# A change to a kernel

A Trainium2 kernel in Tile. Each change is traced through the code before it is run; then its result is given, and at the end why.

## The inputs

From the reference program:

~~~python
D_MODEL = 1024
BATCH = 1
SEQ = 512
DEPTH = 1
RET_HEADS = 4
RET_V_DIM = D_MODEL // 2 // RET_HEADS
RET_QK_DIM = RET_V_DIM // 2
RET_CHUNK = 128
ATT_HEAD_DIM = 64
ATT_HEADS = D_MODEL // 2 // ATT_HEAD_DIM
DILATED_CONFIGS = ((128, 1), (512, 4), (2048, 16))
N_EXPERTS = 16
EC_CAPACITY_FACTOR = 2
D_FF_EXPERT = 2048
RET_QK_W = RET_HEADS * RET_QK_DIM
RET_V_W = RET_HEADS * RET_V_DIM
ATT_W = ATT_HEADS * ATT_HEAD_DIM
MIX_WIDTH = RET_V_W + ATT_W
IN_PROJ_WIDTH = 2 * RET_QK_W + 2 * RET_V_W + 3 * ATT_W
RMS_EPS = 1e-6
GN_EPS = 1e-5
MASK_VALUE = -1e30
kernel_name = "hybrid_retention_dilated_attn_ec_moe"
_drawn_inputs = setup_inputs
def setup_inputs(seed: int = 0) -> dict:
    key = jax.random.key(seed)
    ks = jax.random.split(key, 20)
    f32 = jnp.float32
    D, F, E = D_MODEL, D_FF_EXPERT, N_EXPERTS
    nrm = lambda k, shape, s: jax.random.normal(k, shape, f32) * s
    base_logit = jnp.log(2.0 ** (5.0 + jnp.arange(RET_HEADS, dtype=f32)) - 1.0)
    return {
        "x": nrm(ks[0], (BATCH, SEQ, D), 1.0),
        "c": nrm(ks[1], (BATCH, D), 1.0),
        "w_ada": nrm(ks[2], (DEPTH, D, 6 * D), 0.5 * D ** -0.5),
        "b_ada": nrm(ks[3], (DEPTH, 6 * D), 0.01),
        "g_pre_mix": 1.0 + nrm(ks[4], (DEPTH, D), 0.01),
        "g_post_mix": 1.0 + nrm(ks[5], (DEPTH, D), 0.01),
        "g_pre_ffn": 1.0 + nrm(ks[6], (DEPTH, D), 0.01),
        "g_post_ffn": 1.0 + nrm(ks[7], (DEPTH, D), 0.01),
        "w_in": nrm(ks[8], (DEPTH, D, IN_PROJ_WIDTH), D ** -0.5),
        "ret_decay_fwd": base_logit[None] + nrm(ks[9], (DEPTH, RET_HEADS), 0.1),
        "ret_decay_bwd": base_logit[None] + nrm(ks[10], (DEPTH, RET_HEADS), 0.1),
        "w_out": nrm(ks[11], (DEPTH, MIX_WIDTH, D), MIX_WIDTH ** -0.5),
        "w_router": nrm(ks[12], (DEPTH, D, E), D ** -0.5),
        "w_gate_e": nrm(ks[13], (DEPTH, E, D, F), D ** -0.5),
        "w_up_e": nrm(ks[14], (DEPTH, E, D, F), D ** -0.5),
        "w_down_e": nrm(ks[15], (DEPTH, E, F, D), F ** -0.5),
    }
def setup_inputs(seed=0):
    import zlib
    import numpy as np
    out = dict(_drawn_inputs(seed))
    spreads = {}
    factors = {'g_pre_mix': 4.082, 'g_post_mix': 3.37, 'g_post_ffn': 8.0}
    for name, (base, spread) in spreads.items():
        noise = np.random.default_rng([zlib.crc32(name.encode()), seed]).standard_normal(out[name].shape)
        drawn = base * np.exp(spread * noise) if base else spread * noise
        out[name] = __import__('jax').numpy.asarray(drawn.astype(out[name].dtype))
    for name, factor in factors.items():
        out[name] = (out[name] * factor).astype(out[name].dtype)
    return out
~~~

## The kernel

This version passes the check below. Parts that the changes do not touch are left out, as marked.

~~~python
from contextlib import ExitStack
import numpy as np
import concourse.bass as bass
import concourse.tile as tile
from concourse import mybir
from concourse.masks import make_identity
from concourse._compat import with_exitstack
F32 = mybir.dt.float32
BF16 = mybir.dt.bfloat16
F32R = mybir.dt.float32r
AF = mybir.ActivationFunctionType
ALU = mybir.AluOpType
AX = mybir.AxisListType
P = 128
S = 512
NT = S // P
D = 1024
KC = D // P
AH = 8
DH = 64
E = 16
CAP = 64
RMS_EPS = 1e-6
GN_EPS = 1e-5
XW = 896
BIG = 1e30
C_C, C_B, C_GPM, C_GQM, C_GPF, C_GQF = 0, 8, 56, 64, 72, 80
NCOL = 88
M_SHM, M_SCM, M_GM, M_SHF, M_SCF, M_GF = range(6)
RQ, RK, RV, RG, AQ, AK, AV = 0, 256, 512, 1024, 1536, 2048, 2560
N_A, N_B, N_R, N_C = 2, 5, 4, 2
WARM = 18
KEEP = (30, 3)
@with_exitstack
def layer(ctx, tc, x, c, w_ada, b_ada, g_pre_mix, g_post_mix, g_pre_ffn, g_post_ffn,
          w_in, dec_f, dec_b, w_out, w_router, w_gate, w_up, w_down,
          delta_c, abias_c, iota_c, out):
    nc = tc.nc
    PSUM = bass.MemoryType.PSUM
    def pool(stack, name, bufs=1, **kw):
        return stack.enter_context(tc.tile_pool(name=name, bufs=bufs, reuse_waits="tile", **kw))
    x_t = x.rearrange("(t p) d -> p t d", p=P)
    out_t = out.rearrange("(t p) d -> p t d", p=P)
    const = pool(ctx, "const")
    ring_a = pool(ctx, "ring_a", N_A)
    yx_pool = pool(ctx, "yx")
    ident = const.tile([P, P], F32, name="ident")
    make_identity(nc, ident)
    ones = const.tile([P, 2], F32, name="ones")
    nc.vector.memset(ones, 1.0)
    ones_r = const.tile([P, 2], F32R, name="ones_r")
    nc.vector.tensor_copy(ones_r, ones)
    mhalf = const.tile([P, 1], F32, name="mhalf")
    nc.vector.memset(mhalf, -0.5)
    iota = const.tile([P, CAP], F32, name="iota")
    nc.scalar.dma_start(iota, iota_c.partition_broadcast(P))
    wr = const.tile([P, KC, E], F32, name="wr")
    nc.scalar.dma_start(wr, w_router.rearrange("(k p) e -> p k e", p=P))
    col = const.tile([P, NCOL], F32, name="col")
    sc = const.tile([P, KC], F32, name="sc")
    mod = const.tile([P, 48], F32, name="mod")
    yx = yx_pool.tile([P, 4096], F32, name="yx")
    yT = yx.rearrange("p (k s) -> p k s", k=KC)
    x1 = yx.rearrange("p (t d) -> p t d", t=NT)
    def rsqrt(pl, ss, n, eps, name, width=1):
        v = pl.tile([P, width], F32, name=name + "v")
        nc.vector.tensor_scalar(v, ss, 1.0 / n, eps, ALU.mult, ALU.add)
        r = pl.tile([P, width], F32, name=name)
        nc.gpsimd.tensor_tensor(r, v, mhalf[:, 0:1].to_broadcast([P, width]), ALU.pow)
        return r
    def rows_of(dst, o, bank):
        for n in range(2):
            b = bank()
            for j in range(4):
                cj = o + 4 * n + j
                nc.tensor.matmul(b[:, P * j:P * j + P], lhsT=mod[:, cj:cj + 1].to_broadcast([P, P]), rhs=ident, start=True, stop=True)
            nc.scalar.copy(dst[:, 512 * n:512 * n + 512], b)
    def mm3(o, l, r, start, stop):
        nc.tensor.matmul(o, lhsT=l[0], rhs=r[0], start=start, stop=False)
        nc.tensor.matmul(o, lhsT=l[0], rhs=r[1], start=False, stop=False)
        nc.tensor.matmul(o, lhsT=l[1], rhs=r[0], start=False, stop=stop)
    def split(hi, lo, src):
        nc.scalar.copy(hi, src)
        nc.vector.tensor_tensor(lo, src, hi, ALU.subtract)
    cp, cm, cq = ExitStack(), ExitStack(), ExitStack()
# ... lines 86 to 88 left out
    hparts_of = [[ring_h.tile([P, 4, S], F32R, name="w") for _ in range(2)] for _ in range(2)]
# ... lines 90 to 94 left out
    xT = pa.tile([P, KC, S], F32, name="xT")
# ... lines 96 to 100 left out
    selm = pb.tile([P, 2], F32, name="selm")
    nc.gpsimd.memset(selm, 0.0)
    for m in range(2):
        nc.gpsimd.memset(selm[64 * m:64 * m + 1, m:m + 1], 1.0)
        nc.gpsimd.memset(selm[64 * m + 32:64 * m + 33, m:m + 1], 1.0)
    BLOCKS = ((0, 1), (1, 1), (2, 2), (4, 2), (6, 2))
    slots = {}
    def load_block(i):
# ... lines 109 to 111 left out
        for m in range(2):
            w = ring_x.tile([P, KC, n], F32, name="w")
            c0 = 1024 * m + P * k0
            nc.sync.dma_start(w, w_ada[:, c0:c0 + n].rearrange("(k p) n -> p k n", p=P))
            ws.append(w)
        w = ring_x.tile([P, nk, 768], F32, name="w")
        rws = slice(P * k0, P * (k0 + nk))
        for o, a, n in ((0, AV, 512), (512, AQ, 128), (640, AK, 128)):
            nc.sync.dma_start(w[:, :, o:o + n], w_in[rws, a:a + n].rearrange("(k p) n -> p k n", p=P))
        slots[i] = (ws, w)
    rows = px.tile([NCOL, P], F32, name="rows")
    nc.sync.dma_start(rows[C_C:C_C + KC], c.rearrange("(k p) -> k p", p=P))
    xs = px.tile([P, NT, D], F32, name="xs")
    for t in range(NT):
        nc.sync.dma_start(xs[:, t], x_t[:, t])
    load_block(0)
    for o, v in ((C_B, b_ada), (C_GPM, g_pre_mix), (C_GQM, g_post_mix), (C_GPF, g_pre_ffn), (C_GQF, g_post_ffn)):
# ... lines 129 to 134 left out
    def bank_at(shape=(P, 512)):
        return psp.tile(list(shape), F32, name="at", bufs=4)
    def bank_pj():
        return psj.tile([P, 2, 512], F32, name="pj")
    wm = pb.tile([P, 512], BF16, name="wm")
    nc.vector.memset(wm, 0.0)
    wb = bank_pj()
    for i in range(WARM):
        nc.tensor.matmul(wb[:, i % 2], lhsT=wm[:, :P], rhs=wm, start=True, stop=True)
    ct = bank_at()
    nc.tensor.transpose(ct[:, :NCOL], rows, ident[:NCOL, :NCOL])
    nc.vector.tensor_copy(col, ct[:, :NCOL])
    nc.scalar.activation(sc, col[:, C_C:C_C + KC], AF.Silu)
    ss = px.tile([P, NT], F32, name="ss")
    for t in range(NT):
        junk = px.tile([P, D], BF16, name="junk", bufs=2)
        nc.scalar.activation(junk, xs[:, t], AF.Square, accum_out=ss[:, t:t + 1])
        r = rsqrt(px, ss[:, t:t + 1], D, RMS_EPS, f"r0{t}")
        nc.vector.tensor_scalar(xs[:, t], xs[:, t], r, None, ALU.mult)
    def x_chunk(k):
        tp = bank_at()
        for t in range(NT):
            nc.tensor.transpose(tp[:, P * t:P * t + P], xs[:, t, P * k:P * k + P], ident)
        if k % 2:
            nc.vector.tensor_copy(xT[:, k], tp)
        else:
            nc.scalar.copy(xT[:, k], tp)
    def mod_mm(i):
        k0, nk = BLOCKS[i]
        n = P * nk
        ws = slots[i][0]
        for k in range(KC):
            for m in range(2):
                o = 64 * m + 32 * (k % 2)
                nc.tensor.matmul(ada[o:o + 1, :n], lhsT=sc[:, k:k + 1], rhs=ws[m][:, k], start=(k < 2), stop=(k >= 6), tile_position=(0, o))
        ev = pb.tile([P, 256], F32, name="ev", bufs=2)
        nc.scalar.copy(ev[:, :n], ada[:, :n])
        return ev
    def mod_cols(i, ev):
        k0, nk = BLOCKS[i]
        mc = bank_at()
        for q in range(nk):
            nc.tensor.matmul(mc[:, 2 * q:2 * q + 2], lhsT=ev[:, P * q:P * q + P], rhs=selm, start=True, stop=True)
        j = slice(k0, k0 + nk)
        j8 = slice(8 + k0, 8 + k0 + nk)
        nc.vector.tensor_tensor(mod[:, j], mc[:, 0:2 * nk:2], col[:, C_B + k0:C_B + k0 + nk], ALU.add)
        nc.vector.tensor_tensor(mod[:, j8], mc[:, 1:2 * nk:2], col[:, C_B + 8 + k0:C_B + 8 + k0 + nk], ALU.add)
        nc.vector.scalar_tensor_tensor(mod[:, j8], mod[:, j8], 1.0, col[:, C_GPM + k0:C_GPM + k0 + nk], ALU.add, ALU.mult)
    def h_chunk(k):
        h = w512.tile([P, S], F32, name="w5")
        nc.scalar.activation(hhi[k], xT[:, k], AF.Identity, bias=mod[:, k:k + 1], scale=mod[:, 8 + k:9 + k])
        nc.vector.tensor_scalar(h, xT[:, k], mod[:, 8 + k:9 + k], mod[:, k:k + 1], ALU.mult, ALU.add)
        nc.vector.tensor_tensor(hlo[k], h, hhi[k], ALU.subtract)
    def wsplit(raw, shape):
        hi = wsp.tile([P] + shape, F32R, name="hi")
        lo = wsp.tile([P] + shape, F32R, name="lo")
        split(hi, lo, raw)
        return hi, lo
    def hparts(k, f=slice(0, S)):
        return hhi[k][:, f], hlo[k][:, f]
    x_chunk(0)
    x_chunk(1)
    x_chunk(2)
    ada = bank_at()
    nc.vector.memset(ada, 0.0)
    mod_cols(0, mod_mm(0))
    pj = [bank_pj(), bank_pj()]
    av_banks = [pj[0][:, 0], pj[0][:, 1], pj[1][:, 0], pj[1][:, 1]]
    qk_banks = [bank_at(), bank_at()]
    ev = mod_mm(1)
    for i, (k0, nk) in enumerate(BLOCKS):
        for q in range(nk):
# ... lines 207 to 210 left out
            hi = pb.tile([P, 256], F32R, name="hi2", bufs=2)
            lo = pb.tile([P, 256], F32R, name="lo2", bufs=2)
# ... lines 213 to 215 left out
            for t in range(NT):
                mm3(av_banks[t], hparts(k, slice(P * t, P * t + P)), wn, k == 0, k == KC - 1)
            for j, b in enumerate(qk_banks):
                f = slice(P * j, P * j + P)
                mm3(b, (hi[:, f], lo[:, f]), hparts(k), k == 0, k == KC - 1)
            if k + 3 < KC:
# ... lines 222 to 229 left out
    def ada_block(j, n=512):
        acc = sm.tile([P, n], F32, name="acc", bufs=1)
        for i in range(4):
            w = late.tile([P, 2, n], F32, name="wa", bufs=2)
            nc.sync.dma_start(w, w_ada[256 * i:256 * i + 256, P * j:P * j + n].rearrange("(k p) n -> p k n", p=P))
            for k in range(2):
                if i == 0 and k == 0:
                    nc.vector.tensor_scalar(acc, w[:, 0], sc[:, 0:1], None, ALU.mult)
                else:
                    nc.vector.scalar_tensor_tensor(acc, w[:, k], sc[:, 2 * i + k:2 * i + k + 1], acc, ALU.mult, ALU.add)
                yield 1
        ah = w512.tile([P, n], F32R, name="ah", tag="w5")
        al = w512.tile([P, n], F32R, name="al", tag="w5")
        split(ah, al, acc)
        yield 1
        b = bank_at()
        m = n // P
        for i in range(m):
            f = slice(P * i, P * i + P)
            nc.tensor.matmul(b[:, 2 * i:2 * i + 2], lhsT=ah[:, f], rhs=ones_r, start=True, stop=False)
            nc.tensor.matmul(b[:, 2 * i:2 * i + 2], lhsT=al[:, f], rhs=ones_r, start=False, stop=True)
        nc.vector.tensor_tensor(mod[:, j:j + m], b[:, 0:2 * m:2], col[:, C_B + j:C_B + j + m], ALU.add)
    late = pool(cm, "late")
    tabs = pool(cm, "tabs", 3)
    rg = late.tile([P, NT, 512], F32, name="rg")
    rv = late.tile([P, NT, 512], F32, name="rv")
    z = late.tile([P, 64], F32, name="z")
    qk = pool(cq, "qk", 2, side="right")
    pts = pool(cq, "pts", 2, side="right")
    av = pts.tile([P, NT, 512], F32, name="av", bufs=1)
    def qk_evac(pl, bq, bk, scale, name):
        qs = pl.tile([P, 2, S], F32R, name="qs" + name)
        kh = pl.tile([P, 2, S], F32R, name="kh" + name)
        kl = pl.tile([P, S], F32R, name="kl" + name)
        for e in range(2):
            u = slice(DH * e, DH * e + DH)
            v = slice(DH * (1 - e), DH * (1 - e) + DH)
            nc.scalar.activation(qs[u, e], bq[u], AF.Copy, scale=scale)
            nc.vector.scalar_tensor_tensor(qs[v, e], bq[u], scale, qs[u, e], ALU.mult, ALU.subtract)
            nc.scalar.copy(kh[u, e], bk[u])
            nc.vector.tensor_tensor(kl[u], bk[u], kh[u, e], ALU.subtract)
            nc.scalar.copy(kh[v, e], bk[u])
        return qs, kh, kl
    def load_cols(cols):
        w = ring_a.tile([P, KC, 256], F32, name="w")
        o = 0
        for (a, n) in cols:
            nc.sync.dma_start(w[:, :, o:o + n], w_in[:, a:a + n].rearrange("(k p) n -> p k n", p=P))
            o += n
        return w
    def proj_pair(q0, k0, done):
        w = load_cols([(q0, P), (k0, P)])
        b = bank_pj()
        for kk in range(0, KC, 2):
            hi, lo = wsplit(w[:, kk:kk + 2], [2, 256])
            for i in range(2):
                k = kk + i
                for j in range(2):
                    f = slice(P * j, P * j + P)
                    mm3(b[:, j], (hi[:, i, f], lo[:, i, f]), hparts(k), k == 0, k == KC - 1)
                yield 1.28
        done(b[:, 0], b[:, 1])
        yield 0
    def proj_half(c0, done):
        w = load_cols([(c0, 256)])
        b = bank_pj().rearrange("p a (b n) -> p (a b) n", n=256)
        for kk in range(0, KC, 2):
            hi, lo = wsplit(w[:, kk:kk + 2], [2, 256])
            for i in range(2):
                k = kk + i
                for t in range(NT):
                    mm3(b[:, t], hparts(k, slice(P * t, P * t + P)), (hi[:, i], lo[:, i]), k == 0 and t % 2 == 0, k == KC - 1 and t % 2 == 1)
                yield 1.28
        done(b)
        yield 0
    ready = {}
    def attention():
        def scores(hp, e, a, st):
            h = 2 * hp + e
            qs, kh, kl = ready[hp]
            if a == 0:
                st["bias"] = tabs.tile([P, XW], F32, name="tab")
                nc.sync.dma_start(st["bias"], abias_c[h])
                if e == 0:
                    for n in ("den", "rden", "mm"):
                        st[n] = sm.tile([P, 8], F32, name=n)
            i = 4 * e + a
            f = slice(P * a, P * a + P)
            sp = bank_at()
            nc.tensor.matmul(sp, lhsT=qs[:, e, f], rhs=kh[:, e], start=True, stop=False)
            u = slice(DH * e, DH * e + DH)
            nc.tensor.matmul(sp, lhsT=qs[u, e, f], rhs=kl[u], start=False, stop=True)
            mm, den, rden = st["mm"], st["den"], st["rden"]
            t = w512.tile([P, 512], F32, name="w5")
            nc.vector.tensor_tensor_reduce(t, sp, st["bias"][:, 384 - P * a:896 - P * a], 1.0, 3e38, ALU.add, ALU.min, mm[:, i:i + 1])
            p = t
            nc.scalar.activation(p, t, AF.Exp, bias=mm[:, i:i + 1], scale=-1.0, accum_out=den[:, i:i + 1])
            nc.vector.reciprocal(rden[:, i:i + 1], den[:, i:i + 1])
            nc.gpsimd.tensor_scalar(p, p, rden[:, i:i + 1], 1.0, ALU.mult, ALU.mult)
            return p
        def turn(hp, e, a, p):
            if a == 0:
                PT[hp, e] = pts.tile([P, NT, S], F32, name="pT")
            f = slice(P * a, P * a + P)
            tp = bank_at((P, NT, P))
            for j in range(NT):
                nc.tensor.transpose(tp[:, j], p[:, P * j:P * j + P], ident)
            if a == 0:
                nc.vector.tensor_copy(PT[hp, e][:, :, f], tp)
            else:
                nc.scalar.copy(PT[hp, e][:, :, f], tp)
        def values(hp):
            o = bank_at()
            for j in range(NT):
                for e in range(2):
                    h = 2 * hp + e
                    nc.tensor.matmul(o[DH * e:DH * e + DH], lhsT=av[:, j, DH * h:DH * h + DH], rhs=PT[hp, e][:, j],
                                     start=(j == 0), stop=(j == NT - 1), tile_position=(0, DH * e))
            nc.vector.tensor_copy(yT[:, 4 + hp], o)
            set_ready("y%d" % (4 + hp))
        st, queue, PT, pend = {}, [], {}, None
        for hp in range(4):
            while hp not in ready:
                yield None
            for e in range(2):
                for a in range(NT):
                    if pend is not None:
                        values(pend)
                        pend = None
                        yield 1.8
                    if len(queue) >= 2:
                        d = queue.pop(0)
                        turn(*d)
                        if d[1:3] == (1, 3):
                            pend = d[0]
                    queue.append((hp, e, a, scores(hp, e, a, st)))
                    yield 0.86
        while queue:
            turn(*queue.pop(0))
            yield 0.43
        yield 0.5
        values(3)
        yield 1.8
    zz = [z[:, 8 * i:8 * i + 8] for i in range(8)]
    nlg, lg = zz[5], zz[6]
    def decays():
        nc.sync.dma_start(zz[0][:, 0:4], dec_f.partition_broadcast(P))
        nc.sync.dma_start(zz[0][:, 4:8], dec_b.partition_broadcast(P))
        nc.vector.tensor_scalar(zz[4], zz[0], -1.0, None, ALU.mult)
        nc.vector.tensor_tensor(zz[1], zz[0], zz[4], ALU.min)
        nc.scalar.activation(zz[1], zz[1], AF.Exp)
        nc.vector.tensor_scalar(zz[2], zz[1], 2.0, None, ALU.add)
        nc.vector.reciprocal(zz[2], zz[2])
        nc.vector.tensor_tensor(zz[1], zz[1], zz[2], ALU.mult)
        nc.vector.tensor_tensor(zz[2], zz[1], zz[1], ALU.mult)
        nc.vector.memset(zz[3], 2.0 / 19.0)
        for m in range(8, -1, -1):
            nc.vector.tensor_tensor(zz[3], zz[3], zz[2], ALU.mult)
            nc.vector.tensor_scalar(zz[3], zz[3], 2.0 / (2 * m + 1), None, ALU.add)
        nc.vector.tensor_tensor(zz[3], zz[3], zz[1], ALU.mult)
        nc.vector.tensor_scalar(zz[4], zz[4], 0.0, None, ALU.max)
        nc.vector.tensor_tensor(nlg, zz[4], zz[3], ALU.add)
        nc.vector.tensor_scalar(lg, nlg, -1.0, None, ALU.mult)
    def retention():
        pend = []
        def fin(h, yn):
            tp = bank_at()
            for t in range(NT):
                nc.tensor.transpose(tp[:, P * t:P * t + P], yn[:, t], ident)
            nc.vector.tensor_tensor(yT[:, h], tp, rg[:, h], ALU.mult)
            set_ready("y%d" % h)
        for h in range(4):
            while "r%d" % (h // 2) not in ready or "rv%d" % (h // 2) not in ready:
                yield None
            e = h % 2
            w = slice(DH * e, DH * e + DH)
            qs, kh, kl = ready["r%d" % (h // 2)]
            v = tabs.tile([P, XW], F32, name="tab")
            nc.sync.dma_start(v, delta_c)
            u = tabs.tile([P, XW], F32, name="tab")
            nc.vector.tensor_scalar(u, v, 0.0, lg[:, h:h + 1], ALU.max, ALU.mult)
            nc.vector.tensor_scalar(v, v, 0.0, None, ALU.min)
            nc.vector.scalar_tensor_tensor(u, v, nlg[:, 4 + h:5 + h], u, ALU.mult, ALU.add)
            nc.scalar.activation(u, u, AF.Exp)
            As = []
            for a in range(NT):
                f = slice(P * a, P * a + P)
                sp = bank_at()
                nc.tensor.matmul(sp, lhsT=kh[:, e, f], rhs=qs[:, e], start=True, stop=False)
                nc.tensor.matmul(sp, lhsT=kl[w, f], rhs=qs[w, e], start=False, stop=True)
                A = late.tile([P, 512], F32, name="A", bufs=4)
                nc.vector.tensor_tensor(A, sp, u[:, 384 - P * a:896 - P * a], ALU.mult)
                As.append(A)
                yield 0.43
            if pend and "rg%d" % (pend[0][0] // 2) in ready:
                fin(*pend.pop(0))
                yield 0.43
            y = bank_at((P, NT, P))
            for t in range(NT):
                for a in range(NT):
                    nc.tensor.matmul(y[:, t], lhsT=As[a][:, P * t:P * t + P], rhs=rv[:, a, P * h:P * h + P], start=(a == 0), stop=(a == NT - 1))
                yield 0.87
            st = sm.tile([P, NT, 6], F32, name="st")
            mv = sm.tile([P, NT, 2], F32, name="mv")
            for t in range(NT):
                nc.vector.bn_stats(st[:, t], y[:, t])
            for t in range(NT):
                nc.vector.bn_aggr(mv[:, t], st[:, t])
            rs = sm.tile([P, NT], F32, name="rs")
            nc.vector.tensor_scalar(mv[:, :, 1], mv[:, :, 1], GN_EPS, None, ALU.add)
            nc.gpsimd.tensor_tensor(rs, mv[:, :, 1], mhalf[:, 0:1].to_broadcast([P, NT]), ALU.pow)
            yn = late.tile([P, NT, P], F32, name="yn", bufs=1)
            for t in range(NT):
                nc.vector.tensor_scalar(yn[:, t], y[:, t], mv[:, t, 0:1], rs[:, t:t + 1], ALU.subtract, ALU.mult)
            pend.append((h, yn))
        while pend:
            while "rg%d" % (pend[0][0] // 2) not in ready:
                yield None
            yield 0.5
            fin(*pend.pop(0))
            yield 0.5
    def chain(*gens):
        for g in gens:
            yield from g
    def weave(main, *sides):
        debt = [0.0] * len(sides)
        for dt in main:
            for i, (g, rate) in enumerate(sides):
                debt[i] += (dt or 0) * rate
                while debt[i] > 0:
                    v = next(g, "end")
                    if v == "end":
                        debt[i] = -1e9
                    elif v is None:
                        debt[i] = min(debt[i], 0.0)
                        break
                    else:
                        debt[i] -= v
    def flush(g):
        for _ in g:
            pass
    def set_ready(name, v=True):
        ready[name] = v
    set_ready(0, qk_evac(qk, qk_banks[0], qk_banks[1], -0.125, ""))
    for t in range(NT):
        if t % 2:
            nc.vector.tensor_copy(av[:, t], av_banks[t])
        else:
            nc.scalar.copy(av[:, t], av_banks[t])
    def att_pair(hp):
        return proj_pair(AQ + P * hp, AK + P * hp, lambda q, k: set_ready(hp, qk_evac(qk, q, k, -0.125, "")))
    def ret_pair(r):
        return proj_pair(RQ + P * r, RK + P * r, lambda q, k: set_ready("r%d" % r, qk_evac(late, q, k, 0.125, "r%d" % r)))
    def rv_half(i):
        def done(b):
            nc.scalar.copy(rv[:, :, 256 * i:256 * i + 256], b)
            set_ready("rv%d" % i)
        return proj_half(RV + 256 * i, done)
    def rg_pair(i):
        def done(b0, b1):
            nc.scalar.activation(rg[:, 2 * i], b0, AF.Silu)
            nc.scalar.activation(rg[:, 2 * i + 1], b1, AF.Silu)
            set_ready("rg%d" % i)
        return proj_pair(RG + 256 * i, RG + 256 * i + P, done)
    att = attention()
    adas = chain(*[ada_block(j) for j in range(16, 48, 4)])
    ret = retention()
    weave(att_pair(1), (att, 0.6), (adas, 0.8))
# ... lines 498 to 504 left out
    KS = [4, 5, 6, 7, 0, 1, 2, 3]
    wo = {}
    def wo_split(n, i):
        g = slice(512 * n, 512 * n + 512)
        w = ring_a.tile([P, 4, 512], F32, name="w")
        nc.sync.dma_start(w, w_out[512 * i:512 * i + 512, g].rearrange("(k p) n -> p k n", p=P))
        hi = ring_w[n].tile([P, 4, 512], F32R, name="w")
        lo = ring_w[n].tile([P, 4, 512], F32R, name="w")
        for j in range(0, 4, 2):
            split(hi[:, j:j + 2], lo[:, j:j + 2], w[:, j:j + 2])
            for q in (j, j + 1):
                wo[n, 4 * i + q] = (hi[:, q], lo[:, q])
    def mixed(n, t, k, b):
        mm3(b, hparts(k, slice(P * t, P * t + P)), wo[n, k], k == KS[0], k == KS[-1])
    wo_split(0, 1)
    wo_split(0, 0)
    parts_of_y = set()
    def need_y(k):
        if k not in parts_of_y:
            while "y%d" % k not in ready:
                next(ret)
            split(hhi[k], hlo[k], yT[:, k])
            parts_of_y.add(k)
    cj.close()
    psm = pool(cp, "psm", NT, space=PSUM)
    mix0 = [psm.tile([P, 512], F32, name="m") for _ in range(NT)]
    def first_part():
        for k in KS[:6]:
            need_y(k)
            for t in range(NT):
                mixed(0, t, k, mix0[t])
                yield 0.64
    weave(first_part(), (ret, 1.0))
    wo_split(1, 1)
# ... lines 539 to 543 left out
    pos = mp.tile([P, NT, E], F32, name="pos")
    aff = mp.tile([P, NT, E], F32, name="aff")
    rst2 = mp.tile([P, NT], F32, name="rst2")
# ... lines 547 to 552 left out
    nc.vector.tensor_tensor(mod[:, 16:24], mod[:, 16:24], col[:, C_GQM:C_GQM + 8], ALU.mult)
    nc.vector.scalar_tensor_tensor(mod[:, 32:40], mod[:, 32:40], 1.0, col[:, C_GPF:C_GPF + 8], ALU.add, ALU.mult)
    nc.vector.tensor_tensor(mod[:, 40:48], mod[:, 40:48], col[:, C_GQF:C_GQF + 8], ALU.mult)
    GM = po.tile([P, D], F32, name="GM")
    shw = po.tile([P, E], F32, name="shw")
    wrs = po.tile([P, KC, E], F32, name="wrs")
    ss1 = po.tile([P, NT, 4], F32, name="ss1")
    cand = [po.tile([E, n], F32, name=f"cand{i}") for i, n in enumerate((2 * P, CAP + P, CAP + P))]
    m8 = po.tile([E, CAP], F32, name="m8")
    ones_b = po.tile([P, P], BF16, name="ones_b")
    nc.gpsimd.memset(ones_b, 1.0)
    tri = po.tile([P, P], BF16, name="tri")
    nc.gpsimd.memset(tri, 1.0)
    nc.gpsimd.affine_select(out=tri, in_=tri, compare_op=ALU.is_ge, fill=0.0, base=0, pattern=[[1, P]], channel_multiplier=-1)
    f0, f1 = slice(0, 512), slice(512, 1024)
    def square(dst, src, n):
        junk = pw.tile([P, D], BF16, name="junk", bufs=1)
        nc.scalar.activation(junk[:, :n], src, AF.Square, accum_out=dst, scale=1.0 / 32)
    def constants():
        rows_of(GM, 16, bank_at)
        b = bank_at()
        for k in range(KC):
            nc.tensor.matmul(b[:, :E], lhsT=SHc[:, k:k + 1].to_broadcast([P, P]), rhs=wr[:, k], start=(k == 0), stop=(k == KC - 1))
        nc.vector.tensor_copy(shw, b[:, :E])
        nc.vector.tensor_tensor(wrs, wr, GSc.rearrange("p (k o) -> p k o", o=1).to_broadcast([P, KC, E]), ALU.mult)
    def half(n, t, b):
        g = (f0, f1)[n]
        square(ss1[:, t, n:n + 1], b, 512)
        nc.vector.tensor_tensor(x1[:, t, g], b, GM[:, g], ALU.mult)
    def residual(t):
        xr = xrs[t]
        v = pw.tile([P, 2], F32, name="v")
        nc.vector.scalar_tensor_tensor(v[:, 0:1], ss1[:, t, 1:2], RMS_EPS, ss1[:, t, 0:1], ALU.add, ALU.add)
        nc.gpsimd.tensor_tensor(v[:, 1:2], v[:, 0:1], mhalf, ALU.pow)
        for g in (f0, f1):
            nc.vector.scalar_tensor_tensor(x1[:, t, g], x1[:, t, g], v[:, 1:2], xr[:, g], ALU.mult, ALU.add)
    def route(t):
        x1T = pw.tile([P, KC, P], F32, name="x1T")
# ... lines 591 to 600 left out
        v = pw.tile([P, 1], F32, name="r2v")
# ... lines 602 to 606 left out
        lgt = pw.tile([P, E], F32, name="lgt")
        nc.vector.scalar_tensor_tensor(lgt, lp[:, :E], rst2[:, t:t + 1], shw, ALU.mult, ALU.add)
        mx = pw.tile([P, 3], F32, name="mx")
# ... lines 610 to 613 left out
        tp = bank_at()
# ... lines 615 to 617 left out
    def best(src, dst):
        for r in range(CAP // 8):
            m = (m8 if dst is None else dst)[:, 8 * r:8 * r + 8]
            nc.vector.max(m, src)
            if dst is None and r < CAP // 8 - 2:
                keep(KEEP[1], m)
            if r < CAP // 8 - 1:
                nc.vector.match_replace(src, m, src, -1.0)
    xrs = {}
    for t in range(2):
        xrs[t] = pw.tile([P, D], F32, name="xr")
        nc.gpsimd.dma_start(xrs[t], x_t[:, t])
    constants()
    def first_half(t):
        for k in KS[6:]:
            mixed(0, t, k, mix0[t])
        half(0, t, mix0[t])
    def second_half(t):
        if t >= 2:
            xrs[t] = pw.tile([P, D], F32, name="xr")
            nc.gpsimd.dma_start(xrs[t], x_t[:, t])
        mix1 = psm.tile([P, 512], F32, name="m")
        for i, k in enumerate(KS):
            mixed(1, t, k, mix1)
            if t and i == (3, 3, 1, 3)[t]:
                route(t - 1)
        half(1, t, mix1)
        residual(t)
# ... lines 646 to 650 left out
    wb = psm.tile([P, 512], F32, name="m")
    def keep(n, a):
        k = a.shape[0]
        nc.tensor.matmul(wb[:, :a.shape[1]], lhsT=ident[:k, :P], rhs=a, start=True, stop=True)
        for _ in range(n):
            nc.tensor.matmul(wb, lhsT=ones_b, rhs=ones_b.rearrange("p (o n) -> p o n", o=1).to_broadcast([P, 4, P]), start=True, stop=True)
# ... lines 657 to 661 left out
    tp = bank_at()
    nc.tensor.transpose(tp[:, :E], m8[:, CAP - 1:CAP].to_broadcast([E, P]), ident[:E, :E])
    ge = po.tile([P, 2, NT, E], BF16, name="ge")
# ... lines 665 to 673 left out
    cs = po.tile([P, 2, NT, E], F32, name="cs")
# ... lines 675 to 683 left out
    order = [ring_a] * N_A + [ring_b] * N_B + [ring_w[0]] * N_R + [ring_w[1]] * N_R + [ring_h] * N_R + [ring_c] * N_C
    def wtile(shape, src=None):
        t = order[state["n"] % len(order)].tile(shape, F32, name="w")
        state["n"] += 1
        if src is not None:
            nc.sync.dma_start(t, src)
        return t
    def acc_tiles():
        i = max(state["n"] % len(order), N_A)
        state["acc"] = [ring_a.tile([P, 2, D], F32, name="w") for _ in range(N_A)]
        order[:] = order[i:] + order[N_A:i]
        state["n"] = 0
    def acc_at(t, f):
        return state["acc"][t // 2][:, t % 2, f]
    def selection(es, dst, val):
        for t in range(NT):
            for i, e in enumerate(es):
                nc.vector.tensor_scalar(dst[:, t, i], iota, pos[:, t, e:e + 1], val(t, e), ALU.is_equal, ALU.mult)
    def scatter_sel(es, dst=None):
        selg = mw.tile([P, NT, 2, CAP], F32, name="sel")
        selection(es, selg, lambda t, e: aff[:, t, e:e + 1])
        sT = mw.tile([P, S], F32, name="selT") if dst is None else dst
        tp = pst.tile([P, 512], F32, name="tb")
        for t in range(NT):
            nc.tensor.transpose(tp[:, P * t:P * t + P], selg[:, t].rearrange("p e c -> p (e c)"), ident)
        nc.scalar.copy(sT, tp)
        return sT
    def gather(es, xe):
        sel = mw.tile([P, NT, 2, CAP], F32, name="sel")
        selection(es, sel, lambda t, e: rst2[:, t:t + 1])
        for k0 in (0, 4):
            tp = pst.tile([P, 4, P], F32, name="tb")
# ... lines 716 to 727 left out
    def gate_up(ex, xe, between=()):
        gu = [[psg.tile([P, 512], F32, name=f"gu{m}{i}") for i in range(2)] for m in range(2)]
# ... lines 730 to 740 left out
        heT = mw.tile([P, 2, 4, 2, CAP], F32, name="heT")
        for i in range(2):
            sg = mw.tile([P, 512], F32, name="sg")
            nc.scalar.activation(sg, gu[0][i], AF.Silu)
            hh = mw.tile([P, 512], F32, name="hh")
            nc.vector.tensor_tensor(hh, gu[1][i], sg, ALU.mult)
            tp = pst.tile([P, 4, P], F32, name="tb")
# ... lines 748 to 751 left out
    def down(ex, hc):
        yb = psg.tile([P, 512], F32, name="yb")
        for j in range(8):
            w = wtile([P, 2, D], w_down[ex, 256 * j:256 * j + 256].rearrange("(k p) n -> p k n", p=P))
            for k in range(2):
                fc = 2 * j + k
                for n in range(2):
                    nc.tensor.matmul(yb[64 * n:64 * n + 64], lhsT=hc(fc), rhs=w[:, k, 512 * n:512 * n + 512],
                                     start=(fc == 0), stop=(fc == 15), tile_position=(0, 64 * n))
        return yb
    def down_part(ex, hc, c0, n, cuts):
        h = n if n <= 512 else n // 2
        yb = [(m0, h, psg.tile([P, 512], F32, name=nm)) for m0, nm in zip(range(0, n, h), ("yb", "sb"))]
# ... lines 765 to 775 left out
    def scatter(lhsT, rhs, n, first=False):
        f = slice(512 * n, 512 * n + 512)
        for t in range(NT):
            sb = psg.tile([P, 512], F32, name="sb")
            nc.tensor.matmul(sb, lhsT=lhsT[:, P * t:P * t + P], rhs=rhs, start=True, stop=True)
            if first:
                nc.vector.tensor_copy(acc_at(t, f), sb)
            else:
                nc.vector.tensor_tensor(acc_at(t, f), acc_at(t, f), sb, ALU.add)
    def ypart(yp, e, yb):
        nc.vector.tensor_copy(yp[64 * e:64 * e + 64, 0:512], yb[0:64])
        nc.scalar.copy(yp[64 * e:64 * e + 64, 512:1024], yb[64:128])
    for pr in range(E // 2):
        last = pr == E // 2 - 1
        es = (2 * pr, 2 * pr + 1)
        xe = []
        xeT = mw.tile([P, KC, P], F32, name="xeT")
        xe = [xeT[:, :, CAP * e:CAP * e + CAP] for e in range(2)]
        g = gather(es, xeT)
        next(g)
# ... lines 796 to 798 left out
        if last:
# ... lines 800 to 802 left out
            rows_of(GFr, 40, lambda: pst.tile([P, 512], F32, name="tb"))
        ypair = mw.tile([P, D], F32, name="ypair")
# ... lines 805 to 819 left out
    c0 = D - n
    f0, f1 = slice(0, c0), slice(c0, D)
    sf = mw.tile([P, NT, 4], F32, name="sf")
    banks = [[psg.tile([P, 2, n], F32, name=f"gu{m}{i}") for i in range(2)] for m in range(2)]
    accG = wtile([P, 2, NT, n])
    for t in range(NT):
        nc.gpsimd.tensor_copy(accG[:, 0, t], acc_at(t, f1))
        nc.gpsimd.tensor_tensor(accG[:, 1, t], acc_at(t, f1), GFr[:, f1], ALU.mult)
    yb = down_part(E - 1, hc, 0, c0, (2, 2, 2, 2, 2, 2, 2, 2))
    for m in range(2):
        for i in range(2):
            nc.tensor.matmul(banks[m][i], lhsT=ident, rhs=accG[:, m, 2 * i:2 * i + 2], start=True, stop=False)
    yl = mw.tile([P, c0], F32, name="yl", tag="ypair")
    nc.scalar.copy(yl[:, :c0 // 2], yb[0][2][:, :c0 // 2])
    nc.vector.tensor_copy(yl[:, c0 // 2:], yb[1][2][:, :c0 // 2])
    for t in range(NT):
        for m0, m, _ in yb:
            if (2 * t + m0 // m) % 3 < 2:
                b = pst.tile([P, 512], F32, name="tb")
            else:
                b = psg.tile([P, 512], F32, name="sb")
            f = slice(m0, m0 + m)
            nc.tensor.matmul(b[:, :m], lhsT=selT2[:, P * t:P * t + P], rhs=yl[:, f], start=True, stop=True)
            nc.vector.tensor_tensor(acc_at(t, f), acc_at(t, f), b[:, :m], ALU.add)
        junk = mw.tile([P, D], BF16, name="sg")
        nc.scalar.activation(junk[:, :c0], acc_at(t, f0), AF.Square, accum_out=sf[:, t, 0:1], scale=1.0 / 32)
        nc.gpsimd.tensor_tensor(acc_at(t, f0), acc_at(t, f0), GFr[:, f0], ALU.mult)
        nc.vector.tensor_scalar(sf[:, t, 1:2], sf[:, t, 0:1], RMS_EPS, None, ALU.add)
    yb = down_part(E - 1, hc, c0, n, (8, 4, 2, 2))[0][2]
    yl = mw.tile([P, n], F32, name="yl2", tag="hh")
    ylG = mw.tile([P, n], F32, name="ylG", tag="heT")
    nc.scalar.copy(yl, yb[:, :n])
    nc.vector.tensor_tensor(ylG, yb[:, :n], GFr[:, f1], ALU.mult)
    for t in range(NT):
        nc.tensor.matmul(banks[0][t // 2][:, t % 2], lhsT=selT2[:, P * t:P * t + P], rhs=yl, start=False, stop=t % 2 == 1)
    for t in range(NT):
        junk = mw.tile([P, D], BF16, name="sg")
        nc.scalar.activation(junk[:, :n], banks[0][t // 2][:, t % 2], AF.Square, accum_out=sf[:, t, 2:3], scale=1.0 / 32)
        nc.vector.tensor_tensor(sf[:, t, 0:1], sf[:, t, 2:3], sf[:, t, 1:2], ALU.add)
        nc.gpsimd.tensor_tensor(sf[:, t, 3:4], sf[:, t, 0:1], mhalf, ALU.pow)
    for t in range(NT):
        nc.tensor.matmul(banks[1][t // 2][:, t % 2], lhsT=selT2[:, P * t:P * t + P], rhs=ylG, start=False, stop=t % 2 == 1)
    for t in range(NT):
        r = sf[:, t, 3:4]
        nc.vector.scalar_tensor_tensor(acc_at(t, f0), acc_at(t, f0), r, x1[:, t, f0], ALU.mult, ALU.add)
        nc.sync.dma_start(out_t[:, t, f0], acc_at(t, f0))
        nc.vector.scalar_tensor_tensor(acc_at(t, f1), banks[1][t // 2][:, t % 2], r, x1[:, t, f1], ALU.mult, ALU.add)
        nc.scalar.dma_start(out_t[:, t, f1], acc_at(t, f1))
def _tables():
    p = np.arange(P)[:, None]
    xx = np.arange(XW)[None, :]
    d = xx - 384 - p
    a = np.abs(d)
    n = (a <= 64).astype(np.int64) + ((a % 4 == 0) & (a <= 256)) + (a % 16 == 0)
    bias = [np.where(n > 0, a * 2.0 ** -(h + 1) - np.log(np.maximum(n, 1)), BIG).astype(np.float32) for h in range(AH)]
    return d.astype(np.float32), np.stack(bias), np.arange(1, CAP + 1, dtype=np.float32)
_INS = ["x", "c", "w_ada", "b_ada", "g_pre_mix", "g_post_mix", "g_pre_ffn", "g_post_ffn", "w_in",
        "ret_decay_fwd", "ret_decay_bwd", "w_out", "w_router", "w_gate_e", "w_up_e", "w_down_e"]
def kernel(**inputs):
    import concourse.bacc as bacc
    from concourse.bass_utils import run_bass_kernel_spmd
    nc = bacc.Bacc("TRN2", target_bir_lowering=False, num_devices=1)
    arrays, args = {}, []
    for name in _INS:
        a = np.ascontiguousarray(inputs[name])[0]
        arrays["in_" + name] = np.ascontiguousarray(a)
        args.append(nc.dram_tensor("in_" + name, a.shape, mybir.dt.from_np(a.dtype), kind="ExternalInput").ap())
    for name, a in zip(("delta", "abias", "iota"), _tables()):
        arrays["tab_" + name] = a
        args.append(nc.dram_tensor("tab_" + name, a.shape, F32, kind="ExternalInput").ap())
    args.append(nc.dram_tensor("out", (S, D), F32, kind="ExternalOutput").ap())
    with tile.TileContext(nc) as tc:
        layer(tc, *args)
    r = run_bass_kernel_spmd(nc, [arrays], core_ids=[0])
    return r.results[0]["out"][None]
~~~

## The check

Each version is built for the chip and then run in the instruction-level simulator with its race detector on. The run must end, and the outputs must be finite and agree with the reference within bounds. A version can fail by a data race, a semaphore race, a deadlock, NaN or inf, wrong values, a read of memory that it has not written, or a refusal by the build. The simulator fills memory that was never written with NaN and refuses most reads of bytes that still belong to an earlier tile. Tile gives a tile its slot at its first write; tiles of one tag take their slots in the order in which the code first writes them, while other ready work may be reordered; a deadlock over slots is found when the kernel is built. The race detector takes semaphore waits and drains, with what follows from them, as order. Queue order serves between TensorE's matmuls and transposes, except in the row-tile case below; on another engine it does not order a compute instruction's write after an earlier compute instruction's read, whatever the distance. It also counts as data races, when nothing orders them, two engines on one PSUM bank and 32-partition quadrant, reads included; two matmuls from different row tiles of one tiling mode into one bank and quadrant; and two Pool instructions in which different Q7 cores both read or both write the same 16 partitions, the cores being counted from each operand's start partition. A wait on an engine's compute instruction covers its earlier compute instructions. Most reads of SBUF or PSUM bytes last written under another tensor's name are refused, padding included.

## Change 1, to the kernel above

~~~diff
--- before.py
+++ after.py
@@ -53,7 +53,7 @@
     mhalf = const.tile([P, 1], F32, name="mhalf")
     nc.vector.memset(mhalf, -0.5)
     iota = const.tile([P, CAP], F32, name="iota")
-    nc.scalar.dma_start(iota, iota_c.partition_broadcast(P))
+    nc.scalar.dma_start(iota, iota_c[:CAP].partition_broadcast(P))
     wr = const.tile([P, KC, E], F32, name="wr")
     nc.scalar.dma_start(wr, w_router.rearrange("(k p) e -> p k e", p=P))
     col = const.tile([P, NCOL], F32, name="col")
@@ -254,6 +254,8 @@
     rg = late.tile([P, NT, 512], F32, name="rg")
     rv = late.tile([P, NT, 512], F32, name="rv")
     z = late.tile([P, 64], F32, name="z")
+    dec = late.tile([P, 4, P], F32, name="dec")
+    dq = late.tile([P, 4, P], F32, name="dq")
     qk = pool(cq, "qk", 2, side="right")
     pts = pool(cq, "pts", 2, side="right")
     av = pts.tile([P, NT, 512], F32, name="av", bufs=1)
@@ -270,6 +272,15 @@
             nc.vector.tensor_tensor(kl[u], bk[u], kh[u, e], ALU.subtract)
             nc.scalar.copy(kh[v, e], bk[u])
         return qs, kh, kl
+    def ret_evac(bq, bk, name):
+        qs = late.tile([P, 2, S], F32, name="qs" + name)
+        kT = late.tile([P, S], F32, name="kT" + name)
+        for e in range(2):
+            u = slice(DH * e, DH * e + DH)
+            nc.scalar.copy(qs[0:DH, e], bq[u])
+            nc.scalar.copy(qs[DH:P, e], bq[u])
+        nc.scalar.mul(kT, bk, 0.125)
+        return qs, kT
     def load_cols(cols):
         w = ring_a.tile([P, KC, 256], F32, name="w")
         o = 0
@@ -390,6 +401,20 @@
         nc.vector.tensor_scalar(zz[4], zz[4], 0.0, None, ALU.max)
         nc.vector.tensor_tensor(nlg, zz[4], zz[3], ALU.add)
         nc.vector.tensor_scalar(lg, nlg, -1.0, None, ALU.mult)
+        dd = tabs.tile([P, 4, P], F32, name="tab")
+        nc.sync.dma_start(dd[:, 0], delta_c)
+        nc.vector.tensor_scalar(dd[:, 1], dd[:, 0], 0.0, None, ALU.max)
+        nc.vector.tensor_scalar(dd[:, 2], dd[:, 0], 0.0, None, ALU.min)
+        for h in range(4):
+            nc.vector.tensor_scalar(dd[:, 3], dd[:, 1], lg[:, h:h + 1], None, ALU.mult)
+            nc.vector.scalar_tensor_tensor(dec[:, h], dd[:, 2], nlg[:, 4 + h:5 + h], dd[:, 3], ALU.mult, ALU.add)
+        nc.scalar.activation(dec, dec, AF.Exp)
+        pp = tabs.tile([P, P], F32, name="tab")
+        for i, w in enumerate((slice(0, DH), slice(DH, P))):
+            nc.sync.dma_start(pp[w], iota_c[P * i:P * i + P].partition_broadcast(DH))
+            for h in range(4):
+                nc.vector.tensor_scalar(dq[w, h], pp[w], lg[w, 4 * i + h:4 * i + h + 1], None, ALU.mult)
+        nc.scalar.activation(dq, dq, AF.Exp)
     def retention():
         pend = []
         def fin(h, yn):
@@ -398,37 +423,54 @@
                 nc.tensor.transpose(tp[:, P * t:P * t + P], yn[:, t], ident)
             nc.vector.tensor_tensor(yT[:, h], tp, rg[:, h], ALU.mult)
             set_ready("y%d" % h)
+        halves = (slice(0, DH), slice(DH, P))
         for h in range(4):
-            while "r%d" % (h // 2) not in ready or "rv%d" % (h // 2) not in ready:
+            r, e = divmod(h, 2)
+            while "r%d" % r not in ready or "rv%d" % r not in ready:
                 yield None
-            e = h % 2
-            w = slice(DH * e, DH * e + DH)
-            qs, kh, kl = ready["r%d" % (h // 2)]
-            v = tabs.tile([P, XW], F32, name="tab")
-            nc.sync.dma_start(v, delta_c)
-            u = tabs.tile([P, XW], F32, name="tab")
-            nc.vector.tensor_scalar(u, v, 0.0, lg[:, h:h + 1], ALU.max, ALU.mult)
-            nc.vector.tensor_scalar(v, v, 0.0, None, ALU.min)
-            nc.vector.scalar_tensor_tensor(u, v, nlg[:, 4 + h:5 + h], u, ALU.mult, ALU.add)
-            nc.scalar.activation(u, u, AF.Exp)
-            As = []
-            for a in range(NT):
-                f = slice(P * a, P * a + P)
-                sp = bank_at()
-                nc.tensor.matmul(sp, lhsT=kh[:, e, f], rhs=qs[:, e], start=True, stop=False)
-                nc.tensor.matmul(sp, lhsT=kl[w, f], rhs=qs[w, e], start=False, stop=True)
-                A = late.tile([P, 512], F32, name="A", bufs=4)
-                nc.vector.tensor_tensor(A, sp, u[:, 384 - P * a:896 - P * a], ALU.mult)
-                As.append(A)
+            w = halves[e]
+            qs, kT = ready["r%d" % r]
+            if e == 0:
+                kt = late.tile([P, 2, NT, 2, DH], F32, name="kt", bufs=1)
+                tp = bank_at((P, NT, P))
+                for t in range(NT):
+                    nc.tensor.transpose(tp[:, t], kT[:, P * t:P * t + P], ident)
+                for j, u in enumerate(halves):
+                    nc.scalar.mul(kt[:, j, :, 0], tp[:, :, u], dec[:, h + j, P - 1:P])
+                    nc.vector.tensor_scalar(kt[:, j, :, 1], tp[:, :, u], dec[:, h + j, 0:1], None, ALU.mult)
                 yield 0.43
+            sp = bank_at((P, NT, P))
+            for t in range(NT):
+                f = slice(P * t, P * t + P)
+                nc.tensor.matmul(sp[:, t], lhsT=kT[w, f], rhs=qs[w, e, f], start=True, stop=True)
+            A = late.tile([P, NT, P], F32, name="A", bufs=2)
+            nc.vector.tensor_tensor(A, sp, dec[:, h:h + 1].to_broadcast([P, NT, P]), ALU.mult)
+            qd = qs[:, e].rearrange("p (t i) -> p t i", t=NT)
+            nc.vector.tensor_tensor(qd, qd, dq[:, h:h + 1].to_broadcast([P, NT, P]), ALU.mult)
+            yield 0.86
+            hv = slice(P * h, P * h + P)
+            kv = bank_at((P, NT, P))
+            for t in range(NT):
+                nc.tensor.matmul(kv[:, t], lhsT=kt[:, e, t].rearrange("p d c -> p (d c)"), rhs=rv[:, t, hv], start=True, stop=True)
+            T = late.tile([P, NT, P], F32, name="T", bufs=2)
+            for u, order, g in ((halves[0], (0, 1, 2, 3), P - 1), (halves[1], (3, 2, 1, 0), 0)):
+                for a, b, n in zip((None,) + order, order, order[1:]):
+                    if a is None:
+                        nc.vector.tensor_copy(T[u, n], kv[u, b])
+                    else:
+                        nc.vector.scalar_tensor_tensor(T[u, n], T[u, b], dq[u, h, g:g + 1], kv[u, b], ALU.mult, ALU.add)
+            yield 0.86
             if pend and "rg%d" % (pend[0][0] // 2) in ready:
                 fin(*pend.pop(0))
                 yield 0.43
             y = bank_at((P, NT, P))
             for t in range(NT):
-                for a in range(NT):
-                    nc.tensor.matmul(y[:, t], lhsT=As[a][:, P * t:P * t + P], rhs=rv[:, a, P * h:P * h + P], start=(a == 0), stop=(a == NT - 1))
-                yield 0.87
+                nc.tensor.matmul(y[:, t], lhsT=A[:, t], rhs=rv[:, t, hv], start=(t == 0), stop=False)
+            yield 0.86
+            for t in range(NT):
+                u = halves[1] if t == 0 else halves[0] if t == NT - 1 else slice(0, P)
+                nc.tensor.matmul(y[:, t], lhsT=qd[u, t], rhs=T[u, t], start=False, stop=(t == NT - 1))
+            yield 0.86
             st = sm.tile([P, NT, 6], F32, name="st")
             mv = sm.tile([P, NT, 2], F32, name="mv")
             for t in range(NT):
@@ -479,7 +521,7 @@
     def att_pair(hp):
         return proj_pair(AQ + P * hp, AK + P * hp, lambda q, k: set_ready(hp, qk_evac(qk, q, k, -0.125, "")))
     def ret_pair(r):
-        return proj_pair(RQ + P * r, RK + P * r, lambda q, k: set_ready("r%d" % r, qk_evac(late, q, k, 0.125, "r%d" % r)))
+        return proj_pair(RQ + P * r, RK + P * r, lambda q, k: set_ready("r%d" % r, ret_evac(q, k, "r%d" % r)))
     def rv_half(i):
         def done(b):
             nc.scalar.copy(rv[:, :, 256 * i:256 * i + 256], b)
@@ -872,7 +914,8 @@
     a = np.abs(d)
     n = (a <= 64).astype(np.int64) + ((a % 4 == 0) & (a <= 256)) + (a % 16 == 0)
     bias = [np.where(n > 0, a * 2.0 ** -(h + 1) - np.log(np.maximum(n, 1)), BIG).astype(np.float32) for h in range(AH)]
-    return d.astype(np.float32), np.stack(bias), np.arange(1, CAP + 1, dtype=np.float32)
+    up = np.arange(1, P + 1, dtype=np.float32)
+    return d[:, 384:384 + P].astype(np.float32), np.stack(bias), np.concatenate([up, up[::-1]])
 _INS = ["x", "c", "w_ada", "b_ada", "g_pre_mix", "g_post_mix", "g_pre_ffn", "g_post_ffn", "w_in",
         "ret_decay_fwd", "ret_decay_bwd", "w_out", "w_router", "w_gate_e", "w_up_e", "w_down_e"]
 def kernel(**inputs):
~~~

### Trace

1. Hunks in order.
- `iota` load: source becomes `iota_c[:CAP]`.
- New tiles `dec`, `dq` [P,4,P] in `late`.
- `ret_evac`: `qs` [P,2,S] and `kT` [P,S], F32, ScalarE reads of the `pj` banks.
- `decays`: `dd`, `pp` under tag "tab"; fills `dec`, `dq`.
- `retention`: chunked form; tiles `kt` (bufs 1), `A`, `T` (bufs 2); "at" banks `tp`, `sp`, `kv`, `y`; `qs` scaled in place.
- `ret_pair` calls `ret_evac`.
- `_tables`: delta [128,128], iota 256 long.

2. Tables. `iota_c[:64]` is 1..64 as before. `d[:, 384:512]` holds i−p. `dec[p,h,i]` = exp(lg_f·max(i−p,0) + nlg_b·min(i−p,0)), the old formula on the diagonal block. `dq[0:64,h,i]` = γf^(i+1); `dq[64:128,h,i]` uses `lg[w, 4+h]` and 128..1, giving γb^(128−i). All four heads are written on both halves before the Exp. `dd` and `pp` are read only inside `decays`, so their "tab" slots release without waiting on later code.

3. `ret_evac`. e=0: `bq[0:64]` goes to `qs[0:64,0]` and `qs[64:128,0]`; e=1: `bq[64:128]` to both halves of `qs[:,1]`. Every byte of `qs` is written. Only ScalarE reads these banks. The scale 0.125 moves from q to k, applied once per product. SBUF in `late` shrinks per partition: 20480−12288 = 8192 bytes less for q/k, `A` 4096 less; added `dec`, `dq`, `kt`, `T` are 2048+2048+4096+4096 = 12288. Net zero.

4. Cross-chunk arithmetic. Forward key weight `dec[:, h+j, 127]` = γf^(127−p); backward `dec[:, h+j, 0]` = γb^p. `lhsT` is (d c), so `kv` partitions 0..63 are forward, 64..127 backward. Forward loop triples: (None,0,1), (0,1,2), (1,2,3): T1=kv0, T2=T1·γf^128+kv1, T3=T2·γf^128+kv2, with `dq[u,h,127]` = γf^128. Backward: T2=kv3, T1=T2·γb^128+kv2, T0, with `dq[u,h,0]` = γb^128. Query i in chunk t, key p in chunk t−1: (i+1)+(127−p) = i+128−p, the true distance. Backward: (128−i)+p, also the true distance. The algebra matches the old mask.

5. Unwritten halves of `T`. `T[0:64,0]` and `T[64:128,3]` are never written. t=0 reads `halves[1]`, t=3 reads `halves[0]`, t=1,2 read all 128 partitions, both written. No read touches the gaps.

6. In-place `qd`. The `sp` matmuls read `qs[w,e]` and the multiply follows in code, so Tile gives it a wait on them. Each `qs[:, e]` is scaled once, by `dq[:, h]`. `kt` of pair 1 waits for the `kv` matmuls of head 1, which come earlier in code.

7. `tp` read by `nc.scalar.mul` and `nc.vector.tensor_scalar`, same bank, all quadrants. The Trainium skill, "PSUM — Partial Sum Buffer", states that ScalarE and VectorE reads of one bank and quadrant collide. Tile serializes same-bank pairs of two engines within one tile, and `tp` is one tile, which orders them.

8. Written-bits of `y`. `start=(t == 0)` clears the bits of the whole bank on four quadrants (M=128); t=1..3 find clear bits on disjoint columns and overwrite; the second loop finds bits set and adds. One group, sums right. `sp` and `kv` are single matmuls with `start=True`; later clears drop bits, not data.

9. Row tiles in `sp`. Four matmuls with K=64, all at `w`: one row tile per bank. Is the bank's next user from the other tile unordered? A slot passes on only after the VectorE read, which waits on the writes, so order is carried by semaphores.

10. Row tiles in `y`, second loop.
`u = halves[1] if t == 0 else halves[0] if t == NT - 1 else slice(0, P)`
- t=0: operands start at partition 64, K=64, row tile at 64, columns 0..127 of the bank.
- t=1, 2: K=128, full array, columns 128..383.
- t=3: operands start at 0, K=64, row tile at 0, columns 384..511.
`y` is [P,4,128] fp32 = 2048 bytes, one bank; each output covers all four quadrants. The Trainium skill, "TensorE: Matmul & The Clock Gate", ties the row tile to the operands' start partition. So t=0 and t=3 are different row tiles of the 64-row mode writing one bank and quadrant. The PSUM page cited in step 7 states that such writes need software synchronization, and that disjoint columns do not avoid a collision.

11. What orders t=3 after t=0? Tile gives two TensorE instructions queue order only, and the check excludes queue order across row tiles. A semaphore chain could have another engine wait on t=0 and t=3 wait on that engine. The waits of t=3: `qd` and `T[0:64,3]`, VectorE writes made before the `y` loops, which depend on `kv`, `sp` and `dq`, none on `y`. No `yield` lies inside the loop. Other ready work could be placed between them, but nothing printed forces a wait chain there.

12. Do t=1 and t=2 close it? Each is queue-ordered against t=0 and t=3, being of another tiling mode. If the detector chains those orders, t=0 precedes t=3. The check lists waits and drains "with what follows from them" as order and names the row-tile pair as a race on its own; it does not state that queue edges through full-array matmuls chain. The old code gives no precedent: its K=64 matmul was alone in its `sp` bank.

13. Remaining operands. Each `scalar_tensor_tensor` on `T` has one PSUM input, and its SBUF input and pointer scalar share the start partition of `u`. `dq[w,h]`, `pp[w]`, `lg[w]` also start together. Matmul operands are all F32. The call of `decays` and the later `weave` lines are left out; code order there is not guessed. An "at" bank held across a `yield`: only `y`, as before, with four slots.

14. Weighing. Values, first writes, space and slots close in steps 2 to 9 and 13. The open fault is the pair t=0 and t=3 into the `y` bank, first met at head 0. The forecast is a data race on that PSUM bank. The doubt is step 12: if the two full-array matmuls count as ordering, the version should pass.

Verdict before the run: it fails with a data race (chance of passing: 33 in 100).

### Result

The version failed with a data race.

~~~text
PsumBankConflict: PSUM bank conflict (core 0): PE WRITE(at_1508) and the earlier PE WRITE(at_1508) both use PSUM bank 1, partitions 0-31, and nothing orders them: the earlier instruction is PE instruction #754 and engine PE is only synchronized with PE instructions through #724. PSUM collision: two Tensor Engine matmuls from different row tiles (stationary operands at SBUF partitions 64 and 0, tiling mode 64x128) write the same PSUM bank quadrant (partitions 0-127 and 0-127) without ordering. The PE array runs different row tiles of one tiling mode concurrently; on trn2 this is NRT error 1004 (PSUM_COLLISION) at 4 or more fp32 columns per matmul and silently wrong sums at 1-2 columns.
Prior Instruction I-1596 :  PE Matmult out=[dt.float32@at_1508_set:[[512, 128], [1, 128]]] in=[dt.float32@T_1427_set+32768:[[512, 64], [1, 128]], dt.float32@qsr0_1120_set+65536:[[1024, 64], [1, 128]]] start_tensor_calc=False stop_tensor_calc=False tile_size=(64, 128) tile_position=(64, 0) 
Current Instruction I-1599 :  PE Matmult out=[dt.float32@at_1508_set+384:[[512, 128], [1, 128]]] in=[dt.float32@T_1427_set+384:[[512, 64], [1, 128]], dt.float32@qsr0_1120_set+384:[[1024, 64], [1, 128]]] start_tensor_calc=False stop_tensor_calc=True tile_size=(64, 128) tile_position=(0, 0)  update:S[PE_49]+=4
~~~

## Trying a fix

Steps 10 and 11 found this: I-1596 (t=0, operands from partition 64) and I-1599 (t=3, from 0) both write `at_1508`, bank 1, in 64x128 mode. PE #754 is unordered, with synchronization only through #724. Zeroed gaps in `T` permit one full-array mode.

~~~diff
--- before.py
+++ after.py
@@ -454,4 +454,6 @@
                 nc.tensor.matmul(kv[:, t], lhsT=kt[:, e, t].rearrange("p d c -> p (d c)"), rhs=rv[:, t, hv], start=True, stop=True)
             T = late.tile([P, NT, P], F32, name="T", bufs=2)
+            nc.vector.memset(T[halves[0], 0], 0.0)
+            nc.vector.memset(T[halves[1], NT - 1], 0.0)
             for u, order, g in ((halves[0], (0, 1, 2, 3), P - 1), (halves[1], (3, 2, 1, 0), 0)):
                 for a, b, n in zip((None,) + order, order, order[1:]):
@@ -469,6 +471,5 @@
             yield 0.86
             for t in range(NT):
-                u = halves[1] if t == 0 else halves[0] if t == NT - 1 else slice(0, P)
-                nc.tensor.matmul(y[:, t], lhsT=qd[u, t], rhs=T[u, t], start=False, stop=(t == NT - 1))
+                nc.tensor.matmul(y[:, t], lhsT=qd[:, t], rhs=T[:, t], start=False, stop=(t == NT - 1))
             yield 0.86
             st = sm.tile([P, NT, 6], F32, name="st")
~~~

All eight matmuls into `y` now have K=128, so no two row tiles meet in its bank. The gaps of `T` hold zeros and `qd` is finite on all partitions, so the extra products add nothing. VectorE fills the gaps, which avoids a Pool core hazard. SBUF and PSUM totals stay unchanged. The remaining risk is a fault in values or order that the race hid, perhaps involving the left-out call of `decays`. Chance of passing: 83 in 100.

The patched version passed the check.

The pass confirms the forecast: with all eight matmuls into `y` at K=128, no race remains, and the finite, correct output bears out zeroed gaps. The two edits ran together, and the patched version was not run on a chip. The patch cures the fault and keeps the change; it gives up only the half-height products at t=0 and t=3. By the rule, a separate bank for `y[:, 3]`, whose first matmul would need `start=True`, is another way; it was not tried.

## Why change 1 failed

The rule that decides it stands in the message and in the Trainium skill, "PSUM — Partial Sum Buffer": different row tiles of one tiling mode need synchronization before they write one bank and quadrant. Before the change every matmul into `y` used all 128 rows, so queue order served. By the message such a collision is an error on trn2 at this width, but whether these two overlap across two full-array matmuls was not run on a chip.

The trace in hindsight. One remark in step 12 is false: the old K=64 matmul was not alone in its `sp` bank, since a full-array matmul with `start=True` wrote that bank just before it; it was only the one 64-row matmul there. Steps 10 and 11 decided it. The result settles the doubt of step 12: for the detector, the full-array matmuls at t=1 and t=2 give no order. That settles nothing about the chip. The patched version keeps the lines of steps 2 to 4, 6, 7 and 9 and the start flags of step 8, and its pass agrees with those closures. Step 5 held for the failing version; in the patched version the gaps are read, and are written first. Step 13 left the call of `decays` and the later `weave` lines unchecked, since they are left out; the four "at" slots held in the patched version.

To carry over. When a change slices matmul operands to fewer partitions, list the operands' start partition and row count for every matmul that writes the same PSUM bank and quadrant. Two of one tiling mode whose operands start at different partitions need order carried by a semaphore wait or an explicit drain, separate banks or quadrants, operands moved to one start partition, or full-height operands with the unused rows zeroed in one operand and finite in the other.
